# A change to a kernel

A Trainium2 kernel in Tile for eight cores. Each change is traced through the code before it is run; then its result is given, and at the end why.

## The inputs

From the reference program:

~~~python
D_MODEL = 1024
BATCH = 1
SEQ = 1024
DEPTH = 1
HEAD_DIM = 64
ROPE_THETA = 10000.0
EPS = 1e-6
ATTN_SCALE = HEAD_DIM ** -0.5
Q_BLOCK = 128
DSA_HEADS = 8
DSA_Q_RANK = 256
DSA_KV_RANK = 128
IDX_HEADS = 8
IDX_DIM = 64
IDX_SCALE = IDX_HEADS ** -0.5 * IDX_DIM ** -0.5
DSA_TOPK_MAX = 256
NSA_HEADS = 8
NSA_KV_HEADS = 2
NSA_GROUP = NSA_HEADS // NSA_KV_HEADS
CMP_BLOCK = 32
CMP_STRIDE = 16
SLC_BLOCK = 64
SLC_COUNT = 16
WINDOW = 512
FORCE_BONUS = 1e4
MIX_WIDTH = DSA_HEADS * HEAD_DIM + NSA_HEADS * HEAD_DIM
IN_SIZES = (DSA_Q_RANK, DSA_KV_RANK, IDX_DIM, IDX_HEADS,
            NSA_HEADS * HEAD_DIM, 3 * 2 * NSA_KV_HEADS * HEAD_DIM, NSA_HEADS * 3)
IN_WIDTH = sum(IN_SIZES)
MEM_LEN = 256
XATTN_HEADS = 4
XATTN_HEAD_DIM = 128
D_FF = 4 * D_MODEL
kernel_name = "hybrid_dsa_nsa_memory_block"
~~~

## The kernel

This version passes the check below. Parts that the changes do not touch are left out, as marked.

~~~python
import numpy as np
import concourse.bass as bass
import concourse.tile as tile
from concourse import mybir
F32 = mybir.dt.float32
F16 = mybir.dt.float16
BF16 = mybir.dt.bfloat16
ALU = mybir.AluOpType
ACT = mybir.ActivationFunctionType
AX = mybir.AxisListType
NEG = -1.0e30
EPS = 1e-6
NITER = 12
NWARM = 8
ALLC = [list(range(8))]
def input_shard_spec():
    return {
        "mem": (None, "hbm", None),
        "w_xk": (None, None, ("core_a", "core_b")),
        "w_xv": (None, None, ("core_a", "core_b")),
    }
def _bf16(a):
    import ml_dtypes
    return np.ascontiguousarray(a, dtype=np.float32).astype(ml_dtypes.bfloat16)
def _tables():
    inv = (10000.0 ** (-np.arange(32) / 32)).astype(np.float32)
    def cs(pos):
        ang = pos.astype(np.float32)[:, None] * inv[None]
        c, s = np.cos(ang), np.sin(ang)
        return np.concatenate([c, c, -s, s], -1).astype(np.float32)
    i = np.arange(128)
    rope = np.stack([cs(8 * i + c) for c in range(8)])
    ropec = np.zeros((128, 128), np.float32)
    ropec[:63] = cs(np.arange(63) * 16 + 31)
    hh, ii = i // 16, i % 16
    rk, ik = i // 16, i % 16
    dm = np.zeros((8, 128, 128), np.float32)
    wm = np.zeros((8, 128, 128), np.float32)
    cm = np.zeros((8, 128, 8, 63), np.float32)
    fm = np.zeros((8, 128, 8, 128), np.float32)
    n = np.arange(63)
    for c in range(8):
        valid = (ik[None] < ii[:, None]) | ((ik[None] == ii[:, None]) & (rk[None] <= c))
        dm[c] = np.where(valid, 0, NEG)
        wm[c] = np.where(valid, NEG, 0)
        for ib in range(8):
            t = 128 * ib + 8 * ii + c
            cm[c, :, ib] = np.where(16 * n[None] + 31 <= t[:, None], 0, NEG)
        tk = 128 * np.arange(8)[:, None] + (8 * ik + rk)[None]
        fm[c] = np.where(tk[None] <= (8 * i + c)[:, None, None], 0, NEG)
    core = np.concatenate([dm, wm, cm.reshape(8, 128, 504), fm.reshape(8, 128, 1024)], -1)
    rep = np.zeros((128, 8, 8, 16), np.float32)
    rept = np.zeros((128, 8, 128), np.float32)
    for ib in range(8):
        for q in range(16):
            rep[16 * ib + q, ib, :, q] = 1
        rept[i, ib, 16 * ib + ii] = 1
    hm = (hh[:, None] == np.arange(8)[None]).astype(np.float32)
    shared = np.concatenate([rep.reshape(128, 1024), rept.reshape(128, 1024), np.eye(128, dtype=np.float32), hm], -1)
    sharedf = np.concatenate([np.eye(128, dtype=np.float32), ropec, np.broadcast_to(255.0 - np.arange(9, dtype=np.float32), (128, 9))], -1)
    return rope, _bf16(core), _bf16(shared), sharedf
def kernel(tc, ins, outs):
    nc = tc.nc
# ... lines 64 to 67 left out
    shared_d = nc.inline_tensor(shared_np, name="tb_shared")
    ones_d = nc.inline_tensor(np.ones((1, 4096), np.float16), name="tb_ones")
    sharedf_d = nc.inline_tensor(sharedf_np, name="tb_sharedf")
    V, S, G, T, Y = nc.vector, nc.scalar, nc.gpsimd, nc.tensor, nc.sync
# ... lines 72 to 75 left out
    with tc.sbuf_pool(name="pp", bufs=1) as pp, tc.psum_pool(name="ps", bufs=1) as ps:
        cnt = [0]
        def P(shape, dt, name, pool=pp, tag=None, bufs=1):
            cnt[0] += 1
            return pool.tile(shape, dt, name=f"{name}_{cnt[0]}", tag=tag or f"{name}_{cnt[0]}", bufs=bufs)
        def PS(n, dt=F32, tag="a", bufs=2):
            cnt[0] += 1
            return ps.tile([128, n], dt, name=f"ps{tag}_{cnt[0]}", tag=f"ps{tag}", bufs=bufs)
        def row_bc(dst, ap1d, n, eng):
            eng.dma_start(out=dst, in_=ap1d.rearrange("(o n) -> o n", o=1).broadcast_to([128, n]))
# ... lines 86 to 90 left out
        idb = P([128, 128], BF16, "idb")
        idf = sharedf[:, 0:128]
        ropec = sharedf[:, 128:256]
# ... lines 94 to 97 left out
        id16 = P([128, 128], F16, "id16")
        onesb = P([128, 128], BF16, "onesb")
        MKV = P([128, 8, 256], F16, "MKV")
        xg = P([128, 2, 128], BF16, "xg")
        epsc = P([128, 1], F32, "epsc")
        V.memset(epsc[:], EPS)
        def rstd_of(ss, n, dim, pool, name, parts=128, newton=False):
            r = P([128, n], F32, name + "r", pool)
            if not newton:
                S.activation(r[0:parts], ss, ACT.Ln, scale=1.0 / dim, bias=epsc[0:parts])
                S.activation(r[0:parts], r[0:parts], ACT.Exp, scale=-0.5)
                return r
            a = P([128, n], F32, name + "a", pool)
            V.tensor_scalar(a[:], ss, 1.0 / dim, EPS, op0=ALU.mult, op1=ALU.add)
            l = P([128, n], F32, name + "l", pool)
            S.activation(l[:], a[:], ACT.Ln)
            S.activation(r[:], l[:], ACT.Exp, scale=-0.5)
            y2 = P([128, n], F32, name + "y2", pool)
            V.tensor_tensor(y2[:], r[:], r[:], op=ALU.mult)
            V.tensor_tensor(y2[:], y2[:], a[:], op=ALU.mult)
            V.tensor_scalar(y2[:], y2[:], -0.5, 1.5, op0=ALU.mult, op1=ALU.add)
            V.tensor_tensor(r[:], r[:], y2[:], op=ALU.mult)
            return r
        pb_cm = tc.sbuf_pool(name="pb", bufs=1)
        pb = pb_cm.__enter__()
        pa_cm = tc.sbuf_pool(name="pa", bufs=1, side="right", reuse_waits="tile")
        ap = pa_cm.__enter__()
        w_in = P([128, 8, 1760], BF16, "w_in", ap, tag="win")
        core = P([128, 1784], BF16, "core", pb)
        rope = P([128, 128], F32, "rope", pb)
        g1 = P([128, 1024], BF16, "g1", ap)
        Y.dma_start(out=x_sb[:], in_=x_d.rearrange("(i c) d -> i c d", c=8)[:, bass.ds(pid, 1), :].rearrange("i c d -> i (c d)"))
        row_bc(g1[:], w["norm1_g"], 1024, S)
        S.dma_start(out=idb[:], in_=shared_d[:, 2048:2176])
        def w_in_load(a, b):
            Y.dma_start(out=w_in[:, :, a:b], in_=w["w_in"][:, a:b].rearrange("(k p) n -> p k n", p=128))
# ... lines 134 to 144 left out
        hg = P([128, 8, 64], BF16, "hg", pb)
        def gld(slot, ap1d, n=64):
            row_bc(hg[:, slot:slot + n // 64, :].rearrange("p a b -> p (a b)"), ap1d, n, G)
# ... lines 148 to 161 left out
        for dup in range(2):
            for kv in range(2 - dup):
                Y.dma_start(out=wcmp[64 * dup:64 * dup + 64, kv],
                            in_=w["w_nsa_cmp"][kv].rearrange("(j c) d e -> c d j e", c=8)[bass.ds(pid, 1)].rearrange("c d j e -> (c d) j e"))
        pe_r = P([8, 64], BF16, "pe_r", ap)
        Y.dma_start(out=pe_r[:], in_=w["nsa_cmp_pe"].rearrange("a (j c) d -> c (a j) d", c=8)[bass.ds(pid, 1)].rearrange("c a d -> (c a) d"))
        m8 = P([128, 4096], BF16, "m8", tag="wxA")
        mem, gm = m8[:, 0:1024], m8[:, 1024:2048]
        wxkv = m8[:, 2048:4096].rearrange("p (k n) -> p k n", k=8)
        dm, wm = core[:, 0:128], core[:, 128:256]
        fmm = core[:, 760:1784]
        ms_cm = tc.manual_schedule(engines={mybir.EngineType.PE, mybir.EngineType.DVE, mybir.EngineType.Activation, mybir.EngineType.Pool})
        ms_cm.__enter__()
        V.memset(onesb[:], 1.0)
        V.memset(x1[:, 0:512], 0.0)
        warm = PS(512, F32, "p", 4)
        wsrc = x1[:, 0:256].bitcast(BF16)
        for _ in range(NWARM):
            T.matmul(warm[:], onesb[:], wsrc, start=True, stop=True)
        V.tensor_copy(id16[:], idb[:])
        vrow = P([128, 5, 65], F16, "vrow", ap)
        G.memset(vrow[:], 1.0)
        ones1 = P([1, 64], F32, "ones1", ap)
        G.memset(ones1[:], 1.0)
        vc = P([64, 2, 65], F16, "vc", pb)
        G.memset(vc[:], 1.0)
        tpos = P([128, 8, 8, 16], F16, "tpos", pb, tag="tpos")
        hgs = P([128, 2, 64], F32, "hgs", pb)
        K2 = P([128, 2, 1024], F16, "K2", pb)
        Q2 = P([128, 8, 128], F16, "Q2", pb)
        G.memset(Q2[0:64, :, 64:128], 0.0)
        G.memset(Q2[64:128, :, 0:64], 0.0)
        xg32 = P([128, 1024], F32, "xg32", pb, tag="rl", bufs=2)
        xhr = P([128, 1024], BF16, "xhr", ap, tag="r2a")
# ... lines 196 to 201 left out
        def x_tr(i, row, hf):
            xtp[i, hf] = PS(512, BF16, "a")
            for k in range(4):
                kk = 4 * hf + k
                T.transpose(xtp[i, hf][:, k * 128:(k + 1) * 128], row[:, kk * 128:(kk + 1) * 128], idb[:])
            S.copy(xT[i][:, 4 * hf:4 * hf + 4, :].rearrange("p a b -> p (a b)"), xtp[i, hf][:])
# ... lines 208 to 218 left out
        def proj_mm(ci, hls=(0, 1), ks=range(8)):
            a, b = chunks[ci]
            for hl in hls:
                for k in ks:
                    T.matmul(pj[ci][:, 0:b - a], xT[hl][:, k, :], w_in[:, k, a:b], start=(k == 0 and hl == 0), stop=(k == 7 and hl == 1))
        def proj_evac(ci, act):
            a, b = chunks[ci]
            if act:
                S.activation(proj[:, a:b], pj[ci][:, 0:b - a], ACT.Copy, scale=rs1[:, 0:1])
            else:
                V.tensor_scalar(proj[:, a:b], pj[ci][:, 0:b - a], rs1[:, 0:1], None, op0=ALU.mult)
        kvn = proj[:, 968:1736].rearrange("p (b k g d) -> p b k g d", b=3, k=2, g=2)
        def rope_apply(dst, src, n, eng, table, parts=128, mid=None):
            c2 = table[0:parts, 0:64].unsqueeze(1).broadcast_to([parts, n, 64])
            en = "g" if eng is G else "v"
            t1, t2 = [P([128, n, 64], F32, f"rp{i}", ap, tag=f"rp{i}{en}_{n}") for i in (1, 2)]
            eng.tensor_tensor(t1[0:parts], src, c2, op=ALU.mult)
            if mid:
                mid()
            for half in range(2):
                s = table[0:parts, 64 + 32 * half:96 + 32 * half].unsqueeze(1).broadcast_to([parts, n, 32])
                eng.tensor_tensor(t2[0:parts, :, 32 * half:32 * half + 32], src[:, :, 32 - 32 * half:64 - 32 * half], s, op=ALU.mult)
            eng.tensor_tensor(dst, t1[0:parts], t2[0:parts], op=ALU.add)
        khl = P([128, 9, 2, 64], F16, "khl", ap)
        ktl = P([128, 10, 128], F16, "ktl", ap)
        KI = P([128, 8, 128], F16, "KI", ap)
        KR = P([128, 8, 5, 128], F16, "KR", ap)
        VG = P([128, 8, 5, 65], F16, "VG", pb)
        CP = P([128, 8, 256], F32, "CP", tag="wxB")
        KB = P([128, 5, 8, 8, 16], F16, "KB", pb)
        KBv = KB[:].rearrange("p s k r q -> p s (k r q)")
        KIv = P([128, 8, 8, 16], F16, "KIv", pb, tag="KIv")
        cgm = tc.collective(replica_groups=ALLC, shared_outs=[KI[:], KR[:], CP[0:63], VG[:]], sems=4)
        cg_ = cgm.__enter__()
        s0, s1, s2, s3 = cg_.sems
        st = P([128, 2], F32, "st", ap)
        j2 = P([128, 256], F32, "j2", ap)
        j3 = P([128, 128], F32, "j3", ap)
        mu = P([128, 1], F32, "mu", ap)
# ... lines 258 to 319 left out
        qsq1 = P([128, 8, 64], F32, "qsq1", pb, tag="KIv")
# ... lines 321 to 326 left out
        def q_proj(j):
            qp = PS(512, F32, "p", 4)
            n_ = 0
            for t in (cch, ccl):
                for k in range(2):
                    T.matmul(qp[:], t[:, k, :], w_uq[:, k, j * 512:(j + 1) * 512], start=(n_ == 0), stop=(n_ == 3))
                    n_ += 1
            return qp[:].rearrange("p (h d) -> p h d", h=8)
        def q_hilo(j, src, eng, hicopy):
            rope_apply(qr_[j], src, 8, eng, rope)
            hicopy(qh_[j][0], qr_[j].unsqueeze(2).broadcast_to([128, 8, 2, 64]))
            eng.tensor_tensor(qh_[j][1], qr_[j], qh_[j][0][:, :, 0], op=ALU.subtract)
# ... lines 339 to 378 left out
        i0 = cg_.remote_dma_broadcast_einops(KI[:], ktl[:, 5, :], remote_sem=s0, repeat="R p f -> S p R f")
        cg_.wait_inc(s0, i0, acquire=[KI[:]])
        for t in (m8[0:1, 0:1], m8[0:1, 1024:1025], m8[0:1, 2048:2049], xg[0:1, 0, 0:1], core[0:1, 0:1], gB[0:1, 0, 0:1]):
            G.memset(t, 0.0)
# ... lines 383 to 387 left out
        row_bc(xg[:, 0, :], w["xq_norm_g"], 128, Y)
        Y.dma_start(out=core[:], in_=core_d[bass.ds(pid, 1), :, :].rearrange("o p f -> (o p) f"))
        row_bc(gB[:, 0, :], w["norm2_g"], 1024, Y)
        row_bc(gB[:, 1, :], w["norm3_g"], 1024, Y)
        pep = PS(1024, BF16, "a")
        peT = P([64, 8], BF16, "peT", ap)
        T.transpose(pep[0:64, 0:8], pe_r[:], idb[0:8, 0:8])
        S.copy(peT[:], pep[0:64, 0:8])
        S.copy(kvs[:], kvp[:, 0:128])
        kx = kvn[:, 1:3, 0]
        kss = P([128, 5], F32, "kss", ap)
        kh4 = kh[:, 0:4].rearrange("p (a b) d -> p a b d", a=2)
        S.activation(khs[:, 0:4].rearrange("p (a b) d -> p a b d", a=2), kx, ACT.Square)
        S.activation(khs[:, 4], kvs[:, 0:64], ACT.Square)
        q_tr(0, [S.copy, V.tensor_copy], "a", 2)
        cst = PS(512, F32, "p", 4)
        for kv in range(2):
            for j in range(4):
                T.matmul(cst[0:1, kv * 64:(kv + 1) * 64], peT[:, kv * 4 + j:kv * 4 + j + 1], wcmp[0:64, kv, j, :], start=(j == 0), stop=(j == 3))
        csb = P([1, 2, 2, 64], F32, "csb", ap)
        S.copy(csb[:], cst[0:1, 0:128].rearrange("p (k d) -> p k d", k=2).unsqueeze(2).broadcast_to([1, 2, 2, 64]))
        G.tensor_tensor(selw, rept, wq[:].unsqueeze(2).broadcast_to([128, 8, 128]), op=ALU.mult)
        V.tensor_reduce(kss[:], khs, axis=AX.X, op=ALU.add)
        proj_mm(3, (1,))
        V.tensor_copy(KIv[:], KI[:].rearrange("p r (k q) -> p k r q", k=8))
        KIf = KIv[:].rearrange("p k r q -> p (k r q)")
        rk = rstd_of(kss[:], 5, 64, ap, "rk")
        proj_evac(3, True)
        rls = {}
        def ix_qk(bs, rl=None):
            sp = PS(512, F32, "p", 4) if rl is not None else PS(1024, F32, "a")
            if rl is None:
                rl = P([128, 2, 1024], F16, "rl", pb, tag="rl", bufs=2)
            o = 0
            for b in bs:
                nk = 128 * (b + 1)
                for c0 in range(0, nk, 512):
                    c1 = min(nk, c0 + 512)
                    st_ = (o + c0) % 512 == 0
                    T.matmul(sp[:, o + c0:o + c1], qT[0][0][:, b, :], KIf[:, c0:c1], start=st_, stop=False, skip_group_check=True)
                    T.matmul(sp[:, o + c0:o + c1], qT[0][1][0:64, b, :], KIf[0:64, c0:c1], start=False, stop=True, skip_group_check=True)
                rls[b] = (rl, o)
                o += nk
            S.activation(rl[:, 0, 0:o], sp[:, 0:o], ACT.Relu)
            return lambda: V.scalar_tensor_tensor(rl[:, 1, 0:o], sp[:, 0:o], 0.0, rl[:, 0, 0:o], op0=ALU.max, op1=ALU.subtract)
        def ix_sum(b):
            nk = 128 * (b + 1)
            rl, o = rls[b]
            for hl in range(2):
                for c0 in range(0, nk, 512):
                    c1 = min(nk, c0 + 512)
                    T.matmul(scp[c0 // 512][:, 0:c1 - c0], selw[:, b, :], rl[:, hl, o + c0:o + c1], start=(b == 7 and hl == 0), stop=(b == c0 // 128 and hl == 1), skip_group_check=True)
        scp = [PS(512, F32, "p", 4) for _ in range(2)]
        V.tensor_tensor(kh4, kx, rk[:, 0:4].rearrange("p (a b) -> p a b", a=2).unsqueeze(3).broadcast_to([128, 2, 2, 64]), op=ALU.mult)
        V.scalar_tensor_tensor(kh[:, 4], kvs[:, 0:64], rk[:, 4:5], hg[:, 3, :], op0=ALU.mult, op1=ALU.mult)
        V.tensor_tensor(kh4, kh4, hg[:, 1:3, :].unsqueeze(2).broadcast_to([128, 2, 2, 64]), op=ALU.mult)
        rope_apply(kr, kh, 5, V, rope)
        V.tensor_copy(khl[:, 0:5, 0, :], kr)
        V.tensor_tensor(khl[:, 0:5, 1, :], kr, khl[:, 0:5, 0, :], op=ALU.subtract)
        qss = P([128, 2, 8], F32, "qss", pb)
        qnv = proj[:, 456:968].rearrange("p (h d) -> p h d", h=8)
        S.activation(qsq2[:, 1], qnv, ACT.Square)
        lo7 = ix_qk([7])
        cp = PS(512, F32, "p", 4)
        T.matmul(cp[0:63, 0:256], ones1[:, 0:63], csb[:].rearrange("p a b c -> p (a b c)"), start=True, stop=False, skip_group_check=True)
        for kv in range(2):
            for g in range(2):
                for j in range(4):
                    o_ = cp[0:63, kv * 128 + g * 64:kv * 128 + g * 64 + 64]
                    if kv == 0:
                        T.matmul(o_, ktl[:, 6 + g, j:j + 125:2], wcmp[:, 0, j, :], start=False, stop=(j == 3), skip_group_check=True)
                    else:
                        T.matmul(o_, ktl[0:64, 8 + g, j:j + 125:2], wcmp[0:64, 1, j, :], start=False, stop=(j == 3), skip_group_check=True)
        lo6 = ix_qk([6])
        ktp = PS(1024, F16, "p", 4)
        for s_ in range(5):
            T.transpose(ktp[:, s_ * 128:(s_ + 1) * 128], khl[:, s_].rearrange("p a b -> p (a b)"), id16[:])
        S.copy(ktl[:, 0:5].rearrange("p a b -> p (a b)"), ktp[:, 0:640])
        lo3 = ix_qk([3], q2[:, 4096:4608].bitcast(F16).rearrange("p (t n) -> p t n", t=2))
        G.tensor_copy(vrow[:, 0:2, 0:64], kvn[:, 1, 1])
        G.tensor_copy(vrow[:, 2:4, 0:64], kvn[:, 2, 1])
        G.tensor_copy(vrow[:, 4, 0:64], kvs[:, 64:128])
        i2 = cg_.remote_dma_broadcast_einops(VG[:].rearrange("p k a b -> p k (a b)"), vrow[:].rearrange("p a b -> p (a b)"), remote_sem=s2, repeat="R (kb ii) f -> S (R ii) kb f", sizes=dict(ii=16))
        mrow = q2[:, 4608:5120].bitcast(F16)
        G.tensor_tensor(mrow, mem, gm, op=ALU.mult)
        lo7()
        V.tensor_reduce(qss[:, 1], qsq2[:, 1], axis=AX.X, op=ALU.add)
        rq2 = rstd_of(qss[:, 1], 8, 64, ap, "rq2")
        i1 = cg_.remote_dma_broadcast_einops(KR[:].rearrange("p r a b -> p r (a b)"), ktl[:, 0:5, :].rearrange("p a b -> p (a b)"), remote_sem=s1, repeat="R p f -> S p R f")
        lo6()
        lo3()
        V.tensor_tensor(qraw2, qnv, rq2[:].unsqueeze(2).broadcast_to([128, 8, 64]), op=ALU.mult)
        V.tensor_tensor(qraw2, qraw2, hgs[:, 1:2, :].broadcast_to([128, 8, 64]), op=ALU.mult)
        cpm = P([128, 256], F32, "cpm", ap, tag="cpm")
        S.copy(cpm[0:63], cp[0:63, 0:256])
        i3 = cg_.remote_dma_broadcast_einops(CP[0:63], cpm[0:63], remote_sem=s3, repeat="R p f -> S p R f")
        mss = P([128, 1], F32, "mss", ap)
        mj = P([128, 1024], BF16, "mj", ap, tag="junk")
        S.activation(mj[:], mem, ACT.Square, accum_out=mss[:])
        rm = rstd_of(mss[:], 1, 1024, pb, "rm")
        ix_sum(7)
        lo5 = ix_qk([5])
        rope_apply(qr_[2], qraw2, 8, V, rope, mid=lo5)
        cg_.wait_inc(s1, i1, acquire=[KR[:]])
        G.tensor_copy(qh_[2][0], qr_[2].unsqueeze(2).broadcast_to([128, 8, 2, 64]))
        G.tensor_tensor(qh_[2][1], qr_[2], qh_[2][0][:, :, 0], op=ALU.subtract)
        ix_sum(6)
        ix_sum(3)
# ... lines 496 to 498 left out
        for s_ in range(2):
            V.tensor_copy(KB[:, s_], KR[:, :, s_, :].rearrange("p r (k q) -> p k r q", k=8))
        for g in range(2):
            Y.dma_start(out=K2[64 * g:64 * g + 64, 0], in_=KBv[0:64, g])
        V.tensor_scalar(ge[:], proj[:, 1736:1760], -1.0, 80.0, op0=ALU.mult, op1=ALU.min)
        S.activation(ge[:], ge[:], ACT.Exp)
        V.tensor_scalar(ge[:], ge[:], 1.0, None, op0=ALU.add)
        V.reciprocal(gw[:], ge[:])
        gw16 = P([128, 24], F16, "gw16", ap)
        V.tensor_copy(gw16[:], gw[:])
        cg_.wait_inc(s2, i2, acquire=[VG[:]])
        cg_.wait_inc(s3, i3, acquire=[CP[0:63]])
        lo2 = ix_qk([2, 0, 1])
        lo2()
        for s_ in range(2, 5):
            G.tensor_copy(KB[:, s_], KR[:, :, s_, :].rearrange("p r (k q) -> p k r q", k=8))
        for g in range(2):
            Y.dma_start(out=K2[64 * g:64 * g + 64, 1], in_=KBv[0:64, 2 + g])
# ... lines 517 to 519 left out
        def sc_half(c):
            V.tensor_tensor(sc[:, c * 512:(c + 1) * 512], scp[c][:], fmm[:, c * 512:(c + 1) * 512], op=ALU.add)
            V.tensor_reduce(am2[:, c:c + 1], scp[c][:], axis=AX.X, op=ALU.max, apply_absolute_value=True)
        sc_half(1)
        def q2_copy(t):
            for g in range(2):
                S.copy(Q2[64 * g:64 * g + 64].rearrange("p b (h q) -> p b h q", h=8)[:, :, 4 * g:4 * g + 4], t[64 * g:64 * g + 64, :, 4 * g:4 * g + 4])
        q_tr(2, [S.copy, S.copy], also=q2_copy)
        ix_sum(2)
        ix_sum(1)
        ix_sum(0)
        sc_half(0)
        MROW = {"slc": 64, "win": 64, "dsa": 96, "cmp": 64}
        NM = {k: P([128, 1 if k == "cmp" else 2, 136 + MROW[k]], F16, f"negm_{k}", pb) for k in ("slc",)}
        NM["win"] = NM["slc"]
        for k in ("slc",):
            G.memset(NM[k][:], 0.0)
        def nm_at(kind, b, full=False):
            t = 0 if kind == "cmp" else (b // 2) % 2
            return NM[kind][:, t, b:b + 128] if full else NM[kind][:, t, MROW[kind] + b:MROW[kind] + b + 1]
        def lob(kind, b):
            return max(0, b - 4) if kind == "win" else 0
# ... lines 542 to 572 left out
        KS = {"slc": [0, 1], "win": [2, 3], "dsa": [4]}
# ... lines 574 to 597 left out
        KL = [KL4[0:65, i] for i in range(4)]
# ... lines 599 to 601 left out
        wod = P([128, 4, 1024], BF16, "wod", ap)
        won = P([128, 4, 1024], BF16, "won", pp, tag="wxB")
        Y.dma_start(out=won[:], in_=w["w_out"][512:1024, :].rearrange("(k p) n -> p k n", p=128))
        Y.dma_start(out=wod[:], in_=w["w_out"][0:512, :].rearrange("(k p) n -> p k n", p=128))
# ... lines 606 to 608 left out
        for k in range(4):
            Y.dma_start(out=W1[k][:], in_=w["w_ff_in"][k * 128:(k + 1) * 128, :])
        V.reciprocal(inv[:], psc[:])
        s16 = P([128, 1024], F16, "s16", pb)
        V.tensor_scalar(s16[:], sc[:], inv[:, 0:1], -4.0, op0=ALU.mult, op1=ALU.max)
        V.tensor_scalar(psc[:], amax[:], -(2.0 ** -36), None, op0=ALU.mult)
        kcr = CP[0:63, 0, 0:128].rearrange("p (g d) -> p g d", g=2)
        kcs = P([128, 2, 64], F32, "kcs", ap, tag="kcs")
        kc2 = P([128, 2], F32, "kc2", ap)
        kcn = P([128, 2, 64], F32, "kcn", ap)
        kcq = P([128, 2, 64], F32, "kcq", ap)
        kch = P([128, 2, 2, 64], F16, "kch", ap)
        kcT = P([128, 2, 63], F16, "kcT", pb)
        kcL = P([65, 2, 63], F16, "kcL", ap)
        G.memset(kcL[64:65], 1.0)
        mb = P([128, 8, 128], F16, "mb", pb)
        junk = mb[:].rearrange("p a b -> p (a b)")
        mid = P([128, 1], F32, "mid", pb)
        V.memset(mid[:], 0.0)
        cns = P([128, NITER], F32, "cns", pb)
        qn = qT[2]
        PTs, pvs, pvp = {}, {}, {}
        mrow_ps = PS(512, F32, "p", 4)
        def search(it, fill=None):
            half = 2.0 ** -(it + 1)
            cn = cns[:, it:it + 1]
            sg = P([128, 1], F32, "sg", pb, tag="sg")
            V.tensor_scalar(junk, s16[:], mid[:, 0:1], 0.0, op0=ALU.is_ge, op1=ALU.add, accum_out=cn)
            if fill:
                fill()
            V.tensor_scalar(sg[:], cn, 255.5, 0.5, op0=ALU.is_ge, op1=ALU.subtract)
            V.scalar_tensor_tensor(mid[:], sg[:], 2.0 * half, mid[:], op0=ALU.mult, op1=ALU.add)
        def row_pass(kind, bs):
            q = qT[1] if kind == "dsa" else qT[2]
            c0 = 128 * (bs[0] % 4)
            p0 = MROW[kind]
            n = 128 * len(bs)
            mr = PS(512, F32, "p", 4) if kind == "cmp" else mrow_ps
            for j, b in enumerate(bs):
                T.matmul(mr[:, c0 + 128 * j:c0 + 128 * j + 128], nm_at(kind, b, True), id16[:], start=True, stop=True, skip_group_check=True)
            S.copy(q[1][p0:p0 + 1, bs[0]:bs[0] + len(bs), :].rearrange("p b n -> p (b n)"), mr[p0:p0 + 1, c0:c0 + n])
        def keep_warm(n_):
            for _ in range(n_):
                T.matmul(mrow_ps[:], onesb[:], fmm[:, 0:512], start=True, stop=True, skip_group_check=True)
# ... lines 653 to 688 left out
            def finish():
                for kb, v, s0_ in tile_:
                    nv = len(v)
                    if dsa:
                        T.matmul(tpv[:, s0_:s0_ + nv, :], KLd[0:97, v[0] // 2, 128 * kb:128 * kb + 128], q[1][0:97, v[0]:v[0] + nv, :], start=False, stop=True, skip_group_check=True)
                        continue
                    for gi, kslot in enumerate(ks):
                        T.matmul(tpv[:, s0_:s0_ + nv, gw_ * gi:gw_ * (gi + 1)], KL[kslot][:, 128 * kb:128 * kb + 128], q[1][0:65, v[0]:v[0] + nv, gw_ * gi:gw_ * (gi + 1)],
                                 start=False, stop=True, skip_group_check=True)
                n = tile_[-1][2] + len(tile_[-1][1])
                S.activation(pt[:, 0:n, :].rearrange("p b n -> p (b n)"), tp[:, 0:n * 128], ACT.Exp)
            return finish
        def pv_pass(kind, b):
# ... lines 702 to 712 left out
            if b % 4 == 0 and kind != "dsa":
                pv_keep(kind, b // 4, pv)
        def pv_keep(kind, hb, pv):
            if kind not in pvs:
                pvs[kind] = P([128, 8, 65], F32, f"pvs_{kind}", pb)
            S.copy(pvs[kind][:, hb * 4:hb * 4 + 4, :].rearrange("p b c -> p (b c)"), pv[:, 0:260])
        def mem_kv():
            mkp = PS(512, F32, "p", 4)
            for k in range(8):
                T.matmul(mkp[:, 0:256], mT[:, k, :], wxkv[:, k, :], start=(k == 0), stop=(k == 7))
            S.activation(mkj[:], mkp[:, 0:128], ACT.Square, scale=rm[:, 0:1], accum_out=mks[:])
            S.activation(mkv[:, 128:256], mkp[:, 128:256], ACT.Copy, scale=rm[:, 0:1])
            S.activation(mkk[:], mkp[:, 0:128], ACT.Copy, scale=rm[:, 0:1])
            rmk = rstd_of(mks[:], 1, 128, ap, "rmk")
            return lambda: V.scalar_tensor_tensor(mkn2[:], mkk[:], rmk[:, 0:1], xgm[:], op0=ALU.mult, op1=ALU.mult)
        def mem_send():
            mkt = PS(1024, F16, "p", 4)
            T.transpose(mkt[:, 0:128], mkn2[:], id16[:])
            S.copy(mkv[:, 0:128], mkt[:, 0:128])
            i4 = cm_.remote_dma_broadcast_einops(MKV[:], mkv[:], remote_sem=s4, repeat="R p f -> S p R f")
            return lambda: cm_.wait_inc(s4, i4, acquire=[MKV[:]])
        mkv = P([128, 256], F16, "mkv", ap)
        mks = P([128, 1], F32, "mks", ap)
        mkj = P([128, 128], F32, "mkj", ap, tag="kcs")
        mkk = P([128, 128], F32, "mkk", ap)
        xgm = P([128, 128], F32, "xgm", ap)
        G.tensor_tensor(xgm[:], xg[:, 0, :], xg[:, 1, :], op=ALU.mult)
        G.tensor_scalar(xgm[:], xgm[:], float(128 ** -0.5), None, op0=ALU.mult)
        mkn2 = P([128, 128], F16, "mkn2", ap)
        sct = P([128, 1024], F32, "sct", pb, tag="rl", bufs=2)
        def pool_a():
            G.tensor_tensor(CP[0:63, 0:4], CP[0:63, 0:4], CP[0:63, 4:8], op=ALU.add)
            G.tensor_tensor(CP[0:63, 0:2], CP[0:63, 0:2], CP[0:63, 2:4], op=ALU.add)
            G.tensor_tensor(CP[0:63, 0], CP[0:63, 0], CP[0:63, 1], op=ALU.add)
            G.tensor_copy(vc[0:63, :, 0:64], CP[0:63, 0, 128:256].rearrange("p (g d) -> p g d", g=2))
        def pool_a2():
            for g in range(2):
                S.activation(kcs[0:63, g], kcr[:, g], ACT.Square, accum_out=kc2[0:63, g:g + 1])
            rkc = rstd_of(kc2[0:63], 2, 64, ap, "rkc", parts=63)
            G.tensor_tensor(kcn[0:63], kcr, rkc[0:63].unsqueeze(2).broadcast_to([63, 2, 64]), op=ALU.mult)
            G.tensor_tensor(kcn[0:63], kcn[0:63], hg[0:63, 0:1, :].broadcast_to([63, 2, 64]), op=ALU.mult)
            rope_apply(kcq[0:63], kcn[0:63], 2, G, ropec, parts=63)
            G.tensor_copy(kch[0:63, :, 0, :], kcq[0:63])
            G.tensor_tensor(kch[0:63, :, 1, :], kcq[0:63], kch[0:63, :, 0, :], op=ALU.subtract)
        qh1 = P([128, 2048], F16, "qh1", pb, tag="selw")
        qh_[1] = (qh1[:, 0:1024].rearrange("p (h b d) -> p h b d", h=8, b=2), qh1[:, 1024:1536].rearrange("p (h d) -> p h d", h=8))
        qr_[1] = P([128, 8, 64], F32, "qr1", pb, tag="KIv")[:]
        def pool_b():
            rq1 = rstd_of(qss[:, 0], 8, 64, pb, "rq1")
            G.tensor_tensor(qraw1[:], qraw1[:], rq1[:].unsqueeze(2).broadcast_to([128, 8, 64]), op=ALU.mult)
            G.tensor_tensor(qraw1[:], qraw1[:], hgs[:, 0:1, :].broadcast_to([128, 8, 64]), op=ALU.mult)
            rope_apply(qr_[1], qraw1[:], 8, G, rope)
            G.tensor_copy(qh_[1][0], qr_[1].unsqueeze(2).broadcast_to([128, 8, 2, 64]))
            G.tensor_tensor(qh_[1][1], qr_[1], qh_[1][0][:, :, 0], op=ALU.subtract)
        def pool_c():
            G.tensor_tensor(sct[:], sct[:], sc[:], op=ALU.add)
        def cmp_t():
            kcp = PS(1024, F16, "a")
            for g in range(2):
                T.transpose(kcp[:, g * 64:g * 64 + 63], kch[0:63, g].rearrange("p a b -> p (a b)"), id16[0:63, 0:63])
            kc2v = kcp[:, 0:128].rearrange("p (g n) -> p g n", g=2)
            S.copy(kcT[:], kc2v[:, :, 0:63])
            S.copy(kcL[0:64], kc2v[0:64, :, 0:63])
        def cmp_max():
            cs_ = PS(512, F32, "p", 4)
            csv = cs_[:, 0:504].rearrange("p (b n) -> p b n", b=8)
            T.matmul(cs_[:, 0:504], idb[:], core[:, 256:760], start=True, stop=False, skip_group_check=True)
            for b in range(8):
                for g in range(2):
                    T.matmul(csv[64 * g:64 * g + 64, b, :], qn[0][:, b, 64 * g:64 * g + 64], kcT[:, g, :], start=False, stop=True, skip_group_check=True)
            def red():
                cm32 = P([128, 8], F32, "cm32", ap)
                V.tensor_reduce(cm32[:], csv, axis=AX.X, op=ALU.max, negate=True)
                V.tensor_scalar(NM["cmp"][:, 0, 64:72], cm32[:], 60000.0, None, op0=ALU.min)
            return red
        def cmp_dg():
            row_pass("cmp", (0, 1, 2, 3))
            row_pass("cmp", (4, 5, 6, 7))
        PTc = P([128, 8, 128], F16, "PTc", pb, tag="qT01")
        def cmp_st():
            ctp = PS(1024, F32, "a")
            for b in range(8):
                o_ = ctp[0:63, b * 128:(b + 1) * 128]
                T.matmul(o_, core[:, 256 + 63 * b:256 + 63 * b + 63], idb[:], start=(b % 4 == 0), stop=False, skip_group_check=True)
            cv = ctp[0:63, :].rearrange("p (b n) -> p b n", b=8)
            for b0 in (0, 4):
                for g in range(2):
                    for hl in range(2):
                        T.matmul(cv[:, b0:b0 + 4, 64 * g:64 * g + 64], kcL[:, g, :] if hl else kcT[:, g, :], qn[hl][0:65 if hl else 128, b0:b0 + 4, 64 * g:64 * g + 64], start=False, stop=(hl == 1 and g == 1), skip_group_check=True)
            S.activation(PTc[0:63].rearrange("p a b -> p (a b)"), ctp[0:63, :], ACT.Exp)
        def cmp_pv():
            for hb in range(2):
                pv = PS(512, F32, "p", 4)
                for b in range(4 * hb, 4 * hb + 4):
                    for g in range(2):
                        T.matmul(pv[64 * g:64 * g + 64, (b % 4) * 65:(b % 4) * 65 + 65], PTc[0:63, b, 64 * g:64 * g + 64], vc[0:63, g, :], start=True, stop=True)
                pv_keep("cmp", hb, pv)
        y9 = P([128, 9], F32, "y9", pb)
        V.memset(y9[:], NEG)
        hi = P([128, 1], F32, "hi", pb)
        ch = P([128, 1], F32, "ch", pb)
        chs = P([128, NITER], F32, "chs", pb)
# ... lines 815 to 818 left out
        def fin0():
            V.tensor_scalar(hi[:], mid[:], half, None, op0=ALU.add)
            V.scalar_tensor_tensor(chs[:], cns[:], 255.5, cns[:], op0=ALU.is_lt, op1=ALU.mult)
            V.tensor_scalar(los[:], mid[:], -half - 2.0 ** -10, 1.001, op0=ALU.add, op1=ALU.mult)
            V.tensor_scalar(junk, s16[:], hi[:, 0:1], -60000.0, op0=ALU.is_ge, op1=ALU.mult)
            V.tensor_reduce(ch[:], chs[:], axis=AX.X, op=ALU.max)
            V.tensor_tensor(los[:], los[:], amax[:], op=ALU.mult)
        def fin1():
            V.scalar_tensor_tensor(y[:], junk, 1.0e25, sct[:], op0=ALU.mult, op1=ALU.add)
            V.tensor_scalar(ch[:], ch[:], 247.0, None, op0=ALU.max)
        def fin2():
            V.max(y9[:, 0:8], y[:])
            V.tensor_scalar(y9[:], y9[:], los[:, 0:1], None, op0=ALU.max)
            V.scalar_tensor_tensor(y9[:], ix9, ch[:, 0:1], y9[:], op0=ALU.is_equal, op1=ALU.mult)
            V.tensor_reduce(thr[:], y9[:], axis=AX.X, op=ALU.add)
            V.tensor_scalar(junk, sct[:], thr[:, 0:1], -60000.0, op0=ALU.is_lt, op1=ALU.mult)
            for bp in (3, 2, 1, 0):
                Y.dma_start(out=KLd[64:96, bp, 0:256 * bp + 256], in_=junk[32 * bp:32 * bp + 32, 0:256 * bp + 256])
            for k in (4, 5):
                V.memset(W1[k][0:1, 0:1], 0.0)
                Y.dma_start(out=W1[k][:], in_=w["w_ff_in"][k * 128:(k + 1) * 128, :])
# ... lines 840 to 843 left out
        id2 = id16[:].rearrange("p (k t i) -> p t k i", k=4, t=2)
        def o_tr(O, oT, b0, b1, cp):
            op_ = PS(512, F32, "p", 4)
            for b in range(b0, b1):
                for par in range(2):
                    T.matmul(op_[64 * par:64 * par + 64, (b - b0) * 64:(b - b0 + 1) * 64], O[:, b, :], id2[:, par], start=True, stop=True, skip_group_check=True)
            cp(oT[:, :, b0:b1, :], op_[:, 0:64 * (b1 - b0)].rearrange("p (b k i) -> p k b i", b=b1 - b0, k=4))
        def o_proj(oT, wo, last, nhs=(0, 1), ks=range(4), c0=0, c1=512):
            for nh in nhs:
                for k in ks:
                    T.matmul(xpa[nh][:, c0:c1], oT[:, k].rearrange("p b i -> p (b i)"), wo[:, k, nh * 512 + c0:nh * 512 + c1], start=False, stop=(last and k == 3), skip_group_check=True)
        def dsa_fin(hb):
            rec = P([128, 8], F32, "rec", ap, tag="rec", bufs=3)
            pvv = pvp["dsa", hb][:, 0:260].rearrange("p (b c) -> p b c", b=4)
            rs_ = slice(hb * 4, hb * 4 + 4)
            V.tensor_scalar(rec[:, rs_], pvv[:, :, 64], 1e-30, None, op0=ALU.max)
            V.reciprocal(rec[:, rs_], rec[:, rs_])
            V.tensor_tensor(Od[:, rs_, :], pvv[:, :, 0:64], rec[:, rs_].unsqueeze(2).broadcast_to([128, 4, 64]), op=ALU.mult)
        on = P([128, 8, 64], F32, "on", pb)
        gate = P([128, 8, 3], F32, "gate", pb)
        gsel = P([128, 8, 3, 8], F32, "gsel", ap)
        def gates():
            for b3 in range(3):
                G.tensor_tensor(gsel[:, :, b3, :], gps[:, :, b3:24:3], hm.unsqueeze(1).broadcast_to([128, 8, 8]), op=ALU.mult)
# ... lines 868 to 884 left out
        def tick(f=None, n_=1):
            for _ in range(n_):
                if dve:
                    dve.pop(0)(f)
                    f = None
            if f:
                f()
        def stream(pairs, hook, hook2):
            n_ = len(pairs)
            for i in range(n_ + 2):
                A = pairs[i] if i < n_ else None
                B = pairs[i - 1] if 1 <= i <= n_ else None
                C = pairs[i - 2] if i >= 2 else None
                bt = [] if B is None else ["cmp"] if B[0] == "cmp" else [(B[0], t) for t in st_tiles(*B)]
                def st_two():
                    fs = []
                    while bt and len(fs) < 2:
                        t = bt.pop(0)
                        fs.append(cmp_st if t == "cmp" else st_pass(*t))
                    for f in fs:
                        f()
# ... lines 906 to 932 left out
        QM = None
        mem_recv = None
        def hook(i):
            if i == 9:
                assert not dve
                V.tensor_reduce(gate[:], gsel[:], axis=AX.X, op=ALU.add)
                nsa_fin(0, "cmp")
            if i == 10:
                nsa_fin(1, "slc")
            if i == 11:
                nsa_fin(2, "win")
            if i == 12:
                mem_recv()
        def hook2(i):
            nonlocal xpa, QM, mem_recv
            if i == 1:
                S.activation(sct[:], tpos[:].rearrange("p a b c -> p (a b c)"), ACT.Copy, scale=psc[:, 0:1])
            if i == 2:
                pool_a2()
                gates()
                pool_c()
            if i == 3:
                V.tensor_reduce(qss[:, 0], qsq1[:], axis=AX.X, op=ALU.add)
                pool_b()
                dve.insert(1, lambda f, g_=mem_kv(): (f and f(), g_()))
            if i == 8:
                mem_recv = mem_send()
            if i == 6:
                QM = P([128, 8, 128], F16, "QM", pb, tag="qT00")
                q_tr(1, [S.copy, S.copy], hls=(0,))
                G.tensor_copy(QM[0:64], qT[1][0][0:64])
            if i == 7:
                q_tr(1, [S.copy, S.copy], hls=(1,))
                hot = rep[64:96, 4:6, :].rearrange("p b n -> p (b n)").unsqueeze(1).broadcast_to([32, 4, 256])
                for t in (QM[64:96], qT[1][1][64:96]):
                    G.tensor_copy(t.rearrange("p (a b) n -> p a (b n)", b=2), hot)
# ... lines 969 to 998 left out
        with tc.sbuf_pool(name="mp", bufs=1, reuse_waits="tile") as mp_:
# ... lines 1000 to 1013 left out
            def sumsq(src, name):
                j = P([128, 1024], BF16, name + "j", mp_, tag="nj")
                s_ = P([128, 2], F32, name + "s", mp_)
                for nh in range(2):
                    S.activation(j[:, nh * 512:(nh + 1) * 512], src[nh][:], ACT.Square, accum_out=s_[:, nh:nh + 1])
                return s_
# ... lines 1020 to 1060 left out
            def stay_warm(n_):
                for _ in range(n_):
                    T.matmul(qsp[:], id16[:], wxo[:, 0, 0:512], start=True, stop=True, skip_group_check=True)
# ... lines 1064 to 1114 left out
            for ci, (a, b) in enumerate(((0, 256), (256, 512), (512, 768), (768, 1024))):
# ... lines 1116 to 1120 left out
                with tc.collective(replica_groups=ALLC, shared_outs=[oall[:]], sems=1) as co:
                    (so,) = co.sems
                    io = co.remote_dma_broadcast_einops(oall[:], orow[:, a:b], remote_sem=so, repeat="R p f -> S p R f")
                    if ci:
                        G.dma_start(out=outv[:, :, a - 256:b - 256], in_=oprev[:])
                    co.wait_inc(so, io, acquire=[oall[:]])
                oprev = oall
                if ci == 3:
# ... lines 1129 to 1132 left out
~~~

## The check

Each version is built for the chip and then run in the instruction-level simulator with its race detector on. The run must end, and the outputs must be finite and agree with the reference within bounds. A version can fail by a data race, a semaphore race, a deadlock, NaN or inf, wrong values, a read of memory that it has not written, or a refusal by the build. The simulator fills memory that was never written with NaN and refuses most reads of bytes that still belong to an earlier tile. Tile gives a tile its slot at its first write; tiles of one tag take their slots in the order in which the code first writes them, while other ready work may be reordered; a deadlock over slots is found when the kernel is built. The race detector takes semaphore waits and drains, with what follows from them, as order. Queue order serves between TensorE's matmuls and transposes, except in the row-tile case below; on another engine it does not order a compute instruction's write after an earlier compute instruction's read, whatever the distance. It also counts as data races, when nothing orders them, two engines on one PSUM bank and 32-partition quadrant, reads included; two matmuls from different row tiles of one tiling mode into one bank and quadrant; and two Pool instructions in which different Q7 cores both read or both write the same 16 partitions, the cores being counted from each operand's start partition. A wait on an engine's compute instruction covers its earlier compute instructions. Most reads of SBUF or PSUM bytes last written under another tensor's name are refused, padding included.

## Change 1, to the kernel above

~~~diff
--- before.py
+++ after.py
@@ -32,6 +32,7 @@
     rope = np.stack([cs(8 * i + c) for c in range(8)])
     ropec = np.zeros((128, 128), np.float32)
     ropec[:63] = cs(np.arange(63) * 16 + 31)
+    ropec[64:127] = ropec[:63]
     hh, ii = i // 16, i % 16
     rk, ik = i // 16, i % 16
     dm = np.zeros((8, 128, 128), np.float32)
@@ -48,7 +49,11 @@
             cm[c, :, ib] = np.where(16 * n[None] + 31 <= t[:, None], 0, NEG)
         tk = 128 * np.arange(8)[:, None] + (8 * ik + rk)[None]
         fm[c] = np.where(tk[None] <= (8 * i + c)[:, None, None], 0, NEG)
-    core = np.concatenate([dm, wm, cm.reshape(8, 128, 504), fm.reshape(8, 128, 1024)], -1)
+    ct = np.full((8, 128, 8, 16), 4 * NEG, np.float32)
+    for c in range(8):
+        for g in range(2):
+            ct[c, 64 * g:64 * g + 63] = cm[c, :16].transpose(2, 1, 0)
+    core = np.concatenate([dm, wm, cm.reshape(8, 128, 504), fm.reshape(8, 128, 1024), ct.reshape(8, 128, 128)], -1)
     rep = np.zeros((128, 8, 8, 16), np.float32)
     rept = np.zeros((128, 8, 128), np.float32)
     for ib in range(8):
@@ -123,7 +128,7 @@
         pa_cm = tc.sbuf_pool(name="pa", bufs=1, side="right", reuse_waits="tile")
         ap = pa_cm.__enter__()
         w_in = P([128, 8, 1760], BF16, "w_in", ap, tag="win")
-        core = P([128, 1784], BF16, "core", pb)
+        core = P([128, 1912], BF16, "core", pb)
         rope = P([128, 128], F32, "rope", pb)
         g1 = P([128, 1024], BF16, "g1", ap)
         Y.dma_start(out=x_sb[:], in_=x_d.rearrange("(i c) d -> i c d", c=8)[:, bass.ds(pid, 1), :].rearrange("i c d -> i (c d)"))
@@ -181,9 +186,9 @@
         V.tensor_copy(id16[:], idb[:])
         vrow = P([128, 5, 65], F16, "vrow", ap)
         G.memset(vrow[:], 1.0)
-        ones1 = P([1, 64], F32, "ones1", ap)
+        ones1 = P([1, 128], F32, "ones1", ap)
         G.memset(ones1[:], 1.0)
-        vc = P([64, 2, 65], F16, "vc", pb)
+        vc = P([128, 65], F16, "vc", pb)
         G.memset(vc[:], 1.0)
         tpos = P([128, 8, 8, 16], F16, "tpos", pb, tag="tpos")
         hgs = P([128, 2, 64], F32, "hgs", pb)
@@ -244,11 +249,11 @@
         KI = P([128, 8, 128], F16, "KI", ap)
         KR = P([128, 8, 5, 128], F16, "KR", ap)
         VG = P([128, 8, 5, 65], F16, "VG", pb)
-        CP = P([128, 8, 256], F32, "CP", tag="wxB")
+        CP = P([128, 8, 128], F32, "CP", tag="wxB")
         KB = P([128, 5, 8, 8, 16], F16, "KB", pb)
         KBv = KB[:].rearrange("p s k r q -> p s (k r q)")
         KIv = P([128, 8, 8, 16], F16, "KIv", pb, tag="KIv")
-        cgm = tc.collective(replica_groups=ALLC, shared_outs=[KI[:], KR[:], CP[0:63], VG[:]], sems=4)
+        cgm = tc.collective(replica_groups=ALLC, shared_outs=[KI[:], KR[:], CP[:], VG[:]], sems=4)
         cg_ = cgm.__enter__()
         s0, s1, s2, s3 = cg_.sems
         st = P([128, 2], F32, "st", ap)
@@ -404,8 +409,8 @@
         for kv in range(2):
             for j in range(4):
                 T.matmul(cst[0:1, kv * 64:(kv + 1) * 64], peT[:, kv * 4 + j:kv * 4 + j + 1], wcmp[0:64, kv, j, :], start=(j == 0), stop=(j == 3))
-        csb = P([1, 2, 2, 64], F32, "csb", ap)
-        S.copy(csb[:], cst[0:1, 0:128].rearrange("p (k d) -> p k d", k=2).unsqueeze(2).broadcast_to([1, 2, 2, 64]))
+        csb = P([1, 128], F32, "csb", ap)
+        S.copy(csb[:], cst[0:1, 0:128])
         G.tensor_tensor(selw, rept, wq[:].unsqueeze(2).broadcast_to([128, 8, 128]), op=ALU.mult)
         V.tensor_reduce(kss[:], khs, axis=AX.X, op=ALU.add)
         proj_mm(3, (1,))
@@ -449,11 +454,11 @@
         S.activation(qsq2[:, 1], qnv, ACT.Square)
         lo7 = ix_qk([7])
         cp = PS(512, F32, "p", 4)
-        T.matmul(cp[0:63, 0:256], ones1[:, 0:63], csb[:].rearrange("p a b c -> p (a b c)"), start=True, stop=False, skip_group_check=True)
+        T.matmul(cp[:, 0:128], ones1[:], csb[:], start=True, stop=False, skip_group_check=True)
         for kv in range(2):
             for g in range(2):
                 for j in range(4):
-                    o_ = cp[0:63, kv * 128 + g * 64:kv * 128 + g * 64 + 64]
+                    o_ = cp[64 * g:64 * g + 63, kv * 64:kv * 64 + 64]
                     if kv == 0:
                         T.matmul(o_, ktl[:, 6 + g, j:j + 125:2], wcmp[:, 0, j, :], start=False, stop=(j == 3), skip_group_check=True)
                     else:
@@ -478,9 +483,9 @@
         lo3()
         V.tensor_tensor(qraw2, qnv, rq2[:].unsqueeze(2).broadcast_to([128, 8, 64]), op=ALU.mult)
         V.tensor_tensor(qraw2, qraw2, hgs[:, 1:2, :].broadcast_to([128, 8, 64]), op=ALU.mult)
-        cpm = P([128, 256], F32, "cpm", ap, tag="cpm")
-        S.copy(cpm[0:63], cp[0:63, 0:256])
-        i3 = cg_.remote_dma_broadcast_einops(CP[0:63], cpm[0:63], remote_sem=s3, repeat="R p f -> S p R f")
+        cpm = P([128, 128], F32, "cpm", ap, tag="cpm")
+        S.copy(cpm[:], cp[:, 0:128])
+        i3 = cg_.remote_dma_broadcast_einops(CP[:], cpm[:], remote_sem=s3, repeat="R p f -> S p R f")
         mss = P([128, 1], F32, "mss", ap)
         mj = P([128, 1024], BF16, "mj", ap, tag="junk")
         S.activation(mj[:], mem, ACT.Square, accum_out=mss[:])
@@ -507,7 +512,7 @@
         gw16 = P([128, 24], F16, "gw16", ap)
         V.tensor_copy(gw16[:], gw[:])
         cg_.wait_inc(s2, i2, acquire=[VG[:]])
-        cg_.wait_inc(s3, i3, acquire=[CP[0:63]])
+        cg_.wait_inc(s3, i3, acquire=[CP[:]])
         lo2 = ix_qk([2, 0, 1])
         lo2()
         for s_ in range(2, 5):
@@ -612,14 +617,15 @@
         s16 = P([128, 1024], F16, "s16", pb)
         V.tensor_scalar(s16[:], sc[:], inv[:, 0:1], -4.0, op0=ALU.mult, op1=ALU.max)
         V.tensor_scalar(psc[:], amax[:], -(2.0 ** -36), None, op0=ALU.mult)
-        kcr = CP[0:63, 0, 0:128].rearrange("p (g d) -> p g d", g=2)
+        kcr = CP[:, 0:1, 0:64]
         kcs = P([128, 2, 64], F32, "kcs", ap, tag="kcs")
-        kc2 = P([128, 2], F32, "kc2", ap)
-        kcn = P([128, 2, 64], F32, "kcn", ap)
-        kcq = P([128, 2, 64], F32, "kcq", ap)
-        kch = P([128, 2, 2, 64], F16, "kch", ap)
-        kcT = P([128, 2, 63], F16, "kcT", pb)
-        kcL = P([65, 2, 63], F16, "kcL", ap)
+        kc2 = P([128, 1], F32, "kc2", ap)
+        kcn = P([128, 1, 64], F32, "kcn", ap)
+        kcq = P([128, 1, 64], F32, "kcq", ap)
+        kch = P([128, 3, 64], F16, "kch", ap)
+        kcS = P([128, 63], F16, "kcS", ap)
+        kcT = P([128, 128], F16, "kcT", pb)
+        kcL = P([65, 128], F16, "kcL", ap)
         G.memset(kcL[64:65], 1.0)
         mb = P([128, 8, 128], F16, "mb", pb)
         junk = mb[:].rearrange("p a b -> p (a b)")
@@ -741,19 +747,19 @@
         mkn2 = P([128, 128], F16, "mkn2", ap)
         sct = P([128, 1024], F32, "sct", pb, tag="rl", bufs=2)
         def pool_a():
-            G.tensor_tensor(CP[0:63, 0:4], CP[0:63, 0:4], CP[0:63, 4:8], op=ALU.add)
-            G.tensor_tensor(CP[0:63, 0:2], CP[0:63, 0:2], CP[0:63, 2:4], op=ALU.add)
-            G.tensor_tensor(CP[0:63, 0], CP[0:63, 0], CP[0:63, 1], op=ALU.add)
-            G.tensor_copy(vc[0:63, :, 0:64], CP[0:63, 0, 128:256].rearrange("p (g d) -> p g d", g=2))
+            G.tensor_tensor(CP[:, 0:4], CP[:, 0:4], CP[:, 4:8], op=ALU.add)
+            G.tensor_tensor(CP[:, 0:2], CP[:, 0:2], CP[:, 2:4], op=ALU.add)
+            G.tensor_tensor(CP[:, 0], CP[:, 0], CP[:, 1], op=ALU.add)
+            G.tensor_copy(vc[:, 0:64], CP[:, 0, 64:128])
         def pool_a2():
-            for g in range(2):
-                S.activation(kcs[0:63, g], kcr[:, g], ACT.Square, accum_out=kc2[0:63, g:g + 1])
-            rkc = rstd_of(kc2[0:63], 2, 64, ap, "rkc", parts=63)
-            G.tensor_tensor(kcn[0:63], kcr, rkc[0:63].unsqueeze(2).broadcast_to([63, 2, 64]), op=ALU.mult)
-            G.tensor_tensor(kcn[0:63], kcn[0:63], hg[0:63, 0:1, :].broadcast_to([63, 2, 64]), op=ALU.mult)
-            rope_apply(kcq[0:63], kcn[0:63], 2, G, ropec, parts=63)
-            G.tensor_copy(kch[0:63, :, 0, :], kcq[0:63])
-            G.tensor_tensor(kch[0:63, :, 1, :], kcq[0:63], kch[0:63, :, 0, :], op=ALU.subtract)
+            S.activation(kcs[:, 0:1], kcr, ACT.Square, accum_out=kc2[:])
+            rkc = rstd_of(kc2[:], 1, 64, ap, "rkc")
+            G.tensor_scalar(kcn[:], kcr, rkc[:, 0:1], None, op0=ALU.mult)
+            G.tensor_tensor(kcn[:], kcn[:], hg[:, 0:1, :], op=ALU.mult)
+            rope_apply(kcq[:], kcn[:], 1, G, ropec)
+            G.tensor_copy(kch[:, 0:1], kcq[:])
+            G.tensor_copy(kch[:, 2:3], kch[:, 0:1])
+            G.tensor_tensor(kch[:, 1:2], kcq[:], kch[:, 0:1], op=ALU.subtract)
         qh1 = P([128, 2048], F16, "qh1", pb, tag="selw")
         qh_[1] = (qh1[:, 0:1024].rearrange("p (h b d) -> p h b d", h=8, b=2), qh1[:, 1024:1536].rearrange("p (h d) -> p h d", h=8))
         qr_[1] = P([128, 8, 64], F32, "qr1", pb, tag="KIv")[:]
@@ -768,18 +774,18 @@
             G.tensor_tensor(sct[:], sct[:], sc[:], op=ALU.add)
         def cmp_t():
             kcp = PS(1024, F16, "a")
-            for g in range(2):
-                T.transpose(kcp[:, g * 64:g * 64 + 63], kch[0:63, g].rearrange("p a b -> p (a b)"), id16[0:63, 0:63])
-            kc2v = kcp[:, 0:128].rearrange("p (g n) -> p g n", g=2)
-            S.copy(kcT[:], kc2v[:, :, 0:63])
-            S.copy(kcL[0:64], kc2v[0:64, :, 0:63])
+            for i in range(2):
+                T.transpose(kcp[:, i * 128:(i + 1) * 128], kch[:, i:i + 2].rearrange("p a b -> p (a b)"), id16[:])
+            S.copy(kcS[0:64], kcp[0:64, 0:63])
+            S.copy(kcS[64:128], kcp[64:128, 192:255])
+            S.copy(kcT[:], kcp[:, 0:128])
+            S.copy(kcL[0:64], kcp[0:64, 0:128])
         def cmp_max():
             cs_ = PS(512, F32, "p", 4)
             csv = cs_[:, 0:504].rearrange("p (b n) -> p b n", b=8)
             T.matmul(cs_[:, 0:504], idb[:], core[:, 256:760], start=True, stop=False, skip_group_check=True)
             for b in range(8):
-                for g in range(2):
-                    T.matmul(csv[64 * g:64 * g + 64, b, :], qn[0][:, b, 64 * g:64 * g + 64], kcT[:, g, :], start=False, stop=True, skip_group_check=True)
+                T.matmul(csv[:, b, :], Q2[:, b, :], kcS[:], start=False, stop=True, skip_group_check=True)
             def red():
                 cm32 = P([128, 8], F32, "cm32", ap)
                 V.tensor_reduce(cm32[:], csv, axis=AX.X, op=ALU.max, negate=True)
@@ -788,24 +794,22 @@
         def cmp_dg():
             row_pass("cmp", (0, 1, 2, 3))
             row_pass("cmp", (4, 5, 6, 7))
-        PTc = P([128, 8, 128], F16, "PTc", pb, tag="qT01")
+        PTc = P([128, 8, 64], F16, "PTc", pb, tag="qT01")
         def cmp_st():
-            ctp = PS(1024, F32, "a")
-            for b in range(8):
-                o_ = ctp[0:63, b * 128:(b + 1) * 128]
-                T.matmul(o_, core[:, 256 + 63 * b:256 + 63 * b + 63], idb[:], start=(b % 4 == 0), stop=False, skip_group_check=True)
-            cv = ctp[0:63, :].rearrange("p (b n) -> p b n", b=8)
-            for b0 in (0, 4):
+            ctp = PS(512, F32, "p", 4)
+            cv = ctp[:].rearrange("p (b n) -> p b n", b=8)
+            cmT = core[:, 1784:1912].rearrange("p (b i) -> p b i", b=8).unsqueeze(2).broadcast_to([128, 8, 4, 16])
+            T.matmul(ctp[:], idb[:], cmT, start=True, stop=False, skip_group_check=True)
+            for hl in range(2):
                 for g in range(2):
-                    for hl in range(2):
-                        T.matmul(cv[:, b0:b0 + 4, 64 * g:64 * g + 64], kcL[:, g, :] if hl else kcT[:, g, :], qn[hl][0:65 if hl else 128, b0:b0 + 4, 64 * g:64 * g + 64], start=False, stop=(hl == 1 and g == 1), skip_group_check=True)
-            S.activation(PTc[0:63].rearrange("p a b -> p (a b)"), ctp[0:63, :], ACT.Exp)
+                    T.matmul(cv[64 * g:64 * g + 64], (kcL if hl else kcT)[:, 64 * g:64 * g + 64], qn[hl][0:65 if hl else 128, :, 64 * g:64 * g + 64], start=False, stop=(hl == 1), skip_group_check=True)
+            S.activation(PTc[:].rearrange("p a b -> p (a b)"), ctp[:], ACT.Exp)
         def cmp_pv():
             for hb in range(2):
                 pv = PS(512, F32, "p", 4)
                 for b in range(4 * hb, 4 * hb + 4):
                     for g in range(2):
-                        T.matmul(pv[64 * g:64 * g + 64, (b % 4) * 65:(b % 4) * 65 + 65], PTc[0:63, b, 64 * g:64 * g + 64], vc[0:63, g, :], start=True, stop=True)
+                        T.matmul(pv[64 * g:64 * g + 64, (b % 4) * 65:(b % 4) * 65 + 65], PTc[64 * g:64 * g + 63, b, :], vc[64 * g:64 * g + 63, :], start=True, stop=True)
                 pv_keep("cmp", hb, pv)
         y9 = P([128, 9], F32, "y9", pb)
         V.memset(y9[:], NEG)
@@ -947,12 +951,12 @@
             nonlocal xpa, QM, mem_recv
             if i == 1:
                 S.activation(sct[:], tpos[:].rearrange("p a b c -> p (a b c)"), ACT.Copy, scale=psc[:, 0:1])
+                pool_c()
             if i == 2:
                 pool_a2()
+                V.tensor_reduce(qss[:, 0], qsq1[:], axis=AX.X, op=ALU.add)
                 gates()
-                pool_c()
             if i == 3:
-                V.tensor_reduce(qss[:, 0], qsq1[:], axis=AX.X, op=ALU.add)
                 pool_b()
                 dve.insert(1, lambda f, g_=mem_kv(): (f and f(), g_()))
             if i == 8:
~~~

### Trace

1. The diff in order.
 - Tables: `ropec[64:127] = ropec[:63]`; new `ct` appended to `core`, 1784 to 1912 columns; tile `core` follows.
 - `ones1` becomes [1,128], `vc` [128,65], `csb` [1,128].
 - `CP` becomes [128,8,128] (tag wxB), with shared output, send and acquire on all 128 partitions; `cpm` is [128,128].
 - `cp`: group g moves to partitions 64g, with kv at columns 64·kv.
 - `kcr, kc2, kcn, kcq, kch, kcT, kcL` are reshaped; `kcS` is new; `pool_a`, `pool_a2`, `cmp_t` follow.
 - `cmp_max` uses `Q2` and `kcS`, one matmul per b.
 - `cmp_st`: `ctp` moves from psa (1024) to psp (512); the mask comes from `core[:, 1784:1912]`; `PTc` becomes [128,8,64].
 - `cmp_pv` takes operands at partitions 64g.
 - `hook2`: `pool_c` moves from i==2 to i==1; the `qss[:, 0]` reduce moves from i==3 to i==2.

2. Tables. 128+128+504 = 760, +1024 = 1784, +128 = 1912, so `fmm` and the cm slice keep their columns. `cm[c, :16]` is [16,8,63]; `transpose(2,1,0)` gives [63,8,16], indexed (n, b, i). Rows i<16 have ii = i, so t = 128b+8i+c, as needed. Rows 63 and 127 hold -4e30, finite in bf16. `ropec` takes 63 rows into 64..126; rows 63 and 127 stay zero.

3. `cp`. `T.matmul(cp[:, 0:128], ones1[:], csb[:], start=True` has K=1, M=128, N=128 and writes every partition, 63 and 127 included. Trip kv=0,g=0,j=0 writes `cp[0:63, 0:64]`; kv=0,g=1,j=3 writes `cp[64:127, 0:64]` with `ktl[:, 7, 3:128:2]`, 63 columns; the last trip, kv=1,g=1,j=3, writes `cp[64:127, 64:128]` with K=64. Do two row tiles meet in a quadrant? Every operand starts at SBUF partition 0, so all sit at row 0; only the column tile changes. Bits: only the first matmul has start, and it covers all four quadrants, so the later ones accumulate. `csb` column kv·64+d matches the `cp` column.

4. The send. `S.copy(cpm[:], cp[:, 0:128])` reads only written words. The pattern "R p f -> S p R f" with p=128, f=128 fills `CP` [128,8,128] wholly, as `KI` does with the same shape. Wait and acquire name `CP[:]`, so `pool_a` reads acquired bytes. Tag wxB: `won` needs 4·1024·2 = 8192 bytes, `CP` now 4096; the slot stays at 8192. The last `CP` reader is still in `pool_a2`.

5. `pool_a` and `pool_a2`. The tree adds 4, 2, 1 slots over 128 partitions, all from partition 0, so each Q7 core keeps its own 16 partitions. `vc[:, 0:64]` takes columns 64:128, the V half; column 64 keeps the memset 1.0, now on 128 partitions. `kcr` is [128,1,64], and `accum_out=kc2[:]` gives one sum per row. `rstd_of(kc2[:], 1, ...)` uses parts=128 and `epsc` is full. `rope_apply(kcq[:], kcn[:], 1, G, ropec)` makes t1, t2 of [128,1,64], fully written before use. Does the table reach partitions 64..127? The same tile holds `idf`, a 128-row identity; its load is in lines left out, and the array `sharedf` has 128 rows throughout. Rows 63 and 127 of `kcq` become zero, finite. `kch` ends as [hi, lo, hi], the copy into slot 2 following slot 0.

6. `cmp_t`. Trip i=0 transposes `kch[:, 0:2]`: rows 0:64 hi, rows 64:128 lo, columns 64g+n. Trip i=1 transposes `kch[:, 1:3]`: rows 0:64 lo, rows 64:128 hi, at columns 128:256. So `kcp[64:128, 192:255]` is hi of g=1, n=0..62, and `kcp[0:64, 0:63]` hi of g=0. `kcS` is right. `kcT` is hi over lo, `kcL[0:64]` hi, and row 64 ones by memset. 1024 F16 is 2 KiB, one bank. The outputs are F16 from F16 with unit step and even runs, the form the Trainium skill's PSUM page gives as landing at its own addresses.

7. `cmp_max`. Is `Q2` block diagonal and written? `G.memset(Q2[0:64, :, 64:128], 0.0)` and its partner zero the off blocks; `q2_copy` fills `Q2[64g:64g+64]`, columns 64g..64g+63, from `q_tr(2, ...)`. `q_tr` is partly left out, so the view passed as `t` is not printed. With it, row m<64 meets only `kcS[0:64]`, row m≥64 only `kcS[64:128]`. The old product used hi plus lo of k; now only hi. Does that change values? `red` turns the result into a negated row maximum, which becomes a shift common to all n of a query, and the `vc` ones column gives the sum under the same shift. It cancels; the exponent moves by about 2^-11 relative. Fully masked rows still clamp to 60000.

8. `cmp_st`. `cmT` is [128,8,4,16], 512 columns, against `ctp[:]` [128,512]. Can the shapes differ? `o_tr` already pairs a [128,4,16] operand with 64 flat columns. One start matmul covers the bank. Then hl=0,g=0 writes `cv[0:64]` from `kcT[:, 0:64]` (K=128) and `qn[0]`; the last, hl=1,g=1, writes `cv[64:128]` from `kcL[:, 64:128]` (K=65). All at row 0; N = 8·64 = 512 fits. Column h·16+q meets mask index i=q. Rows 63 and 127 are exp(-4e30 + shift) = 0. `PTc` is written on all 128 partitions; its tag qT01 only gets a smaller tile.

9. `cmp_pv`. For g=1, lhsT and rhs start at partition 64 with K=63, so row tile 64; for g=0, row tile 0. Both write one bank. Do they collide? g=0 writes partitions 0:64, quadrants 0 and 1; g=1 writes 64:128, quadrants 2 and 3, on each of the four b. The Trainium skill's PSUM page quotes a vendor warning on different row tiles in one bank, while its measured collision and the stated check are per bank and quadrant. No quadrant is shared. Each matmul is its own start/stop group, so no bits are needed. Before a pv bank is reused, its evacuation by `S.copy` intervenes.

10. PSUM slots. psp has 4 one-bank buffers. At `cmp_st`, `mrow_ps` is held, and a pv accumulator and an `mr` tile of `row_pass` may be. With `ctp` that makes four, and `ctp` is freed by the Exp that follows at once. `stream` and `pv_pass` are partly left out and `max_pass` wholly, so a fifth holder cannot be excluded. `cs_` must be drained before `cmp_dg` can feed `cmp_st`.

11. `hook2`. `pool_c` now follows the ACT write of `sct` directly; `sc` was written by `sc_half` long before, and `fin1` reads `sct` later. The `qss` reduce reads `qsq1`, whose write is in left-out lines; no printed line between the old and new positions writes it. `qr_[1]`, same tag KIv, is first written in `pool_b`, after it still.

12. Space. pb: core +256, vc -130, kcT +4 bytes. ap: csb, cpm, kcn, kcq, kch shrink by more than ones1 and `kcS` add. The growth is negligible.

13. Weighing. Layouts, masks and padding rows agree all through. The riskiest new access is the two row tiles of `cmp_pv` in one bank, closed by `pv[64 * g:64 * g + 64, ...]`, which keeps them in separate quadrants. What remains is the psp slot count in unseen lines. A pass is the forecast.

Verdict before the run: it passes the check (chance of passing: 82 in 100).

### Result

The version passed the check.

## Why change 1 passed

A near version produced NaN or inf:

~~~text
concourse.bass_interp.WorkerFailure: Worker process crashed during simulation: 2 (exit code 1), 3 (exit code 1), 4 (exit code 1), 5 (exit code 1), 6 (exit code 1)
Worker 2 raised bass_rust.NonfiniteError: dt.float32@psp_272_1278_set:[[512, 128], [1, 512]]_acted has 33 nonfinite elements, 0.05035400390625%
(The other workers' errors are in this exception's `raised`, and on stderr.)
~~~

From that version to this one:

~~~diff
--- before.py
+++ after.py
@@ -50,5 +50,5 @@
         tk = 128 * np.arange(8)[:, None] + (8 * ik + rk)[None]
         fm[c] = np.where(tk[None] <= (8 * i + c)[:, None, None], 0, NEG)
-    ct = np.zeros((8, 128, 8, 16), np.float32)
+    ct = np.full((8, 128, 8, 16), 4 * NEG, np.float32)
     for c in range(8):
         for g in range(2):
@@ -175,5 +175,5 @@
         wxkv = m8[:, 2048:4096].rearrange("p (k n) -> p k n", k=8)
         dm, wm = core[:, 0:128], core[:, 128:256]
-        fmm = core[:, 760:1912]
+        fmm = core[:, 760:1784]
         ms_cm = tc.manual_schedule(engines={mybir.EngineType.PE, mybir.EngineType.DVE, mybir.EngineType.Activation, mybir.EngineType.Pool})
         ms_cm.__enter__()
~~~

The place most easily broken is the padding row in `cmp_st`. Rows 63 and 127 of `cv` have no key: the zero `ropec` rows make `kcq` zero there. But row 64 of `kcL` is ones, so those rows still receive the query's shift, which `red` clamps at 60000. `ct = np.full(..., 4 * NEG, ...)` puts -4e30 there, so Exp gives 0.

The other line that differs only narrows the view `fmm`, whose printed uses all stay below its column 1024. With `np.zeros` the padding exponent is the bare shift. On core 1 the queries 8i+1 of block 0 with t below 31 are i = 0 to 3; all 63 blocks are masked, the shift is 60000, and Exp overflows. That is 4 queries x 4 heads x 2 rows = 32 elements. The message names a psp tile of [128, 512] after activation, likely `ctp`, with 33 nonfinite. This count does not account for the 33rd, and no run shows which element it is.

The rule comes from the message: a nonfinite activation result stops the run, even though `cmp_pv` reads only `64 * g:64 * g + 63` and would skip those rows. The old kernel computed only `ctp[0:63]`, so it had no padding row.

On a chip. No chip run of this version is shown, and a pass in the simulator leaves that open.

The trace in hindsight. Step 8 decided it: "Rows 63 and 127 are exp(-4e30 + shift) = 0", with step 2 giving the mask value and step 5 the zero key rows. The trace did not work out what the mask protects against: without it, the padding row is the shift alone, up to 60000. The pass settles, for this build and simulator, the slot doubt of step 10 and the two row tiles of step 9. Steps 5, 7, 10 and 11 rested partly on left-out lines (the load of `sharedf`, `q_tr`, the psp holders, the write of `qsq1`).

To carry over. When a change widens an Exp over padding rows, work out the exponent those rows receive, including any added shift row, and check that the mask there is more negative than the largest shift, even if no later matmul reads them.
